# A change to a kernel

A Trainium2 kernel in raw Bass for eight cores. Each change is traced through the code before it is run; then its result is given, and at the end why.

## The inputs

From the reference program:

~~~python
D_MODEL = 1024
BATCH = 1
SEQ = 512
DEPTH = 1
GDN_HEADS = 4
GDN_DK = 64
GDN_DV = 64
GDN_CONV = 4
GDN_CHUNK = 64
MOBA_HEADS = 4
MOBA_HD = 64
MOBA_BLOCK = 256
MOBA_TOPK = 3
MOBA_QCHUNK = 32
MLA_HEADS = 4
MLA_Q_LORA = 192
MLA_KV_LORA = 128
MLA_NOPE = 64
MLA_ROPE = 32
MLA_V = 64
MLA_QBLOCK = 128
ROPE_THETA = 10000.0
S5_GROUP = 16
S5_GROUPS = 16
S5_WIDTH = S5_GROUP * S5_GROUPS
S5_STATE = 64
D_FF = 2816
FFN_CONV = 3
EPS = 1e-6
GDN_W = GDN_HEADS * GDN_DV
MOBA_W = MOBA_HEADS * MOBA_HD
MLA_W = MLA_HEADS * MLA_V
D_MIX = GDN_W + MOBA_W + MLA_W + S5_WIDTH
SPLITS = (GDN_HEADS * GDN_DK, GDN_HEADS * GDN_DK, GDN_W, GDN_W, GDN_HEADS, GDN_HEADS,
          MOBA_W, MOBA_W, MOBA_W,
          MLA_Q_LORA, MLA_KV_LORA, MLA_ROPE,
          S5_WIDTH)
N_IN = sum(SPLITS)
kernel_name = 'hymba_style_hybrid_trunk'
~~~

The reference program's inputs, by name, type and shape, before any split over the cores:

~~~text
x: float32 [1, 512, 1024]
norm1_g: float32 [1, 1024]
w_in: float32 [1, 1024, 2408]
gdn_conv_w: float32 [1, 4, 768]
gdn_a_log: float32 [1, 4]
gdn_dt_bias: float32 [1, 4]
gdn_norm_g: float32 [1, 64]
mla_q_norm_g: float32 [1, 192]
mla_w_uq: float32 [1, 192, 384]
mla_kv_norm_g: float32 [1, 128]
mla_w_ukv: float32 [1, 128, 512]
s5_lam_re: float32 [1, 16, 64]
s5_lam_im: float32 [1, 16, 64]
s5_b_re: float32 [1, 16, 64, 16]
s5_b_im: float32 [1, 16, 64, 16]
s5_c_re: float32 [1, 16, 16, 64]
s5_c_im: float32 [1, 16, 16, 64]
s5_d: float32 [1, 16, 16]
s5_log_dt: float32 [1, 16]
s5_glu_w: float32 [1, 256, 256]
s5_glu_b: float32 [1, 256]
w_out: float32 [1, 1024, 1024]
norm2_g: float32 [1, 1024]
ffn_w_up: float32 [1, 1024, 5632]
ffn_conv_w: float32 [1, 3, 5632]
ffn_w_down: float32 [1, 2816, 1024]
final_norm_g: float32 [1024]
~~~

## The kernel

This version passes the check below. Parts that the changes do not touch are left out, as marked.

~~~python
import math
from contextlib import ExitStack
import numpy as np
import concourse.bass as bass
from concourse import mybir
F32 = mybir.dt.float32
BF16 = mybir.dt.bfloat16
ALU = mybir.AluOpType
ACT = mybir.ActivationFunctionType
AX = mybir.AxisListType
CORES = 8
RING = 3
STRIP = 64
P = 128
L = 512
OWN = L // CORES
HALO = 2
WIN = OWN + HALO
W0 = L - WIN
PAD = WIN
D = 1024
KD = D // P
H = 4
HD = 64
PAIRS = H // 2
CH = 64
NCH = L // CH
QC = 2
QT = QC * CH
CONV = 4
QW = QT + CONV
LEVELS = 6
QLORA, KVLORA, ROPE, MLA_QK = 192, 128, 32, 96
G, GW, NS = 16, 16, 64
ST = G * NS // P
PROBS = 3
BLK = 4
DFF = 2816
JF = DFF // P
UPG = JF // 2
EPS = 1e-6
BIG = 1e30
ROUND = 1.5 * 2.0 ** 23
TWO_PI = (6.28125, 1.9350051879882812e-3, 3.0199159819567529e-7)
A_Q, A_K, A_V, A_Z, A_A, A_B, M_Q, M_K, M_V, C_Q, C_KV, C_KR, S_U = (
    0, 256, 512, 768, 1024, 1028, 1032, 1288, 1544, 1800, 1992, 2120, 2152)
MIX_ORDER = [6, 7, 2, 3, 4, 5, 0, 1]
FILL = ["bt", "lt0", "lt1", "lt2", "lt3", "uA", "uB", "z 0", "mk0", "z 1", "mk1", "su", "cq", "horner 0", "bu 0",
        "css", "zm", "bu 1", "kvss", "cqn 0", "scan 0", "mlaq", "mlak0", "mlak1", "y 0", "gelu 0",
        "mlavA", "mlavB", "glu 0", "glu 1", "score 0", "score 1", "diag 0", "score 2", "diag 1"]
LEAD = 0
PACE = (0.0, 0.114, 0.339, 0.424, 0.552, 0.625, 0.714, 0.803, 1.0)
CONSTS = [("ident", P), ("zeros", HALO), ("istack", CH), ("blockones", P), ("dmask", CH), ("level", LEVELS * CH),
          ("selbc", 2 * P), ("seltok", 16), ("scanmask", L), ("steps", P), ("ropec", L), ("ropes", L), ("bmask", 2),
          ("mask", L)]
# ... lines 56 to 59 left out
CONST_COLS = _at
VECS = [("n1", KD), ("n2", KD), ("conv", CONV * 6), ("qn", 2), ("kvn", 1), ("glub", 2), ("sd", 2), ("gn", 1), ("lre", ST),
# ... lines 62 to 66 left out
VEC_COLS = _at
UNIT = 4 * D
IN_UNITS = 6
U_TOK, U_LATE = 2, 5
U_OUT0 = IN_UNITS
U_FFN0 = U_OUT0 + 2
DPU = 4
DOWNS = -(-JF // DPU)
FFN_ORDER = [("up", 0), ("up", 1)]
for _n in range(DOWNS):
    FFN_ORDER += [("up", _g) for _g in (2 * _n + 2, 2 * _n + 3) if _g < UPG] + [("down", _n)]
UNITS = U_FFN0 + len(FFN_ORDER)
WARM = 3
WUQ, WUKV, WGLU = 2 * D, 3 * D, 3 * D + 512
def constants(core):
    c = np.zeros((P, CONST_COLS), np.float32)
    def put(name, a):
        c[:a.shape[0], CO[name]:CO[name] + a.shape[1]] = a
# ... lines 85 to 107 left out
    put("ropec", np.tile(np.concatenate([cos, cos]), (4, 1)))
    put("ropes", np.tile(np.concatenate([-sin, sin]), (4, 1)))
# ... lines 110 to 114 left out
def vectors(a):
    v = np.zeros((P, VEC_COLS), np.float32)
    def put(name, arr, row=0, col=0):
        v[row:row + arr.shape[0], VO[name] + col:VO[name] + col + arr.shape[1]] = arr
# ... lines 119 to 126 left out
    put("gn", np.tile(a["gdn_norm_g"][0][:, None], (2, 1)))
# ... lines 128 to 144 left out
    def cols(at, n, width=P):
        t = np.zeros((KD, P, width), np.float32)
        t[:, :, :n] = w_in[:, at:at + n].reshape(KD, P, n)
        return t.transpose(1, 0, 2).reshape(P, KD * width)
    misc = np.zeros((KD, P, P), np.float32)
    for at, col, n in ((0, C_KR, 32), (32, C_KR + 16, 16), (48, C_KR, 16), (64, A_A, 4), (96, A_B, 4)):
        misc[:, :, at:at + n] = w_in[:, col:col + n].reshape(KD, P, n)
    misc = misc.transpose(1, 0, 2).reshape(P, D)
# ... lines 153 to 155 left out
    both = np.concatenate([w_in[:, M_V:M_V + 256], w_in[:, S_U:S_U + 256]], 1)
# ... lines 157 to 161 left out
    swapped = np.concatenate([rot[:, :, 16:], rot[:, :, :16]], 2)
# ... lines 163 to 166 left out
    glu = a["s5_glu_w"][0].reshape(2, P, 256).transpose(1, 0, 2).reshape(P, 512)
# ... lines 168 to 176 left out
    for i, (part, n) in enumerate(FFN_ORDER):
        u[U_FFN0 + i] = (up if part == "up" else down)[n]
    return u
_INS = ["x", "norm1_g", "w_in", "gdn_conv_w", "gdn_a_log", "gdn_dt_bias", "gdn_norm_g", "mla_q_norm_g",
# ... lines 181 to 183 left out
def hybrid_core(nc, a):
    ctx = ExitStack()
    with ctx:
        def sb(name, shape, dt=F32):
            return ctx.enter_context(nc.sbuf_tensor(name, shape, dt))
        def sem(name):
            return ctx.enter_context(nc.semaphore(name))
        def sems(name):
            return [sem(f"{name}{p}") for p in range(PAIRS)]
# ... lines 193 to 196 left out
        rstd = sb("rstd", [P, L])
# ... lines 198 to 202 left out
        misc = sb("misc", [P, L])
# ... lines 204 to 207 left out
        gk, gv = ([gkv[:, 2 * j + p, :] for p in range(PAIRS)] for j in range(2))
# ... lines 209 to 211 left out
        GDN = 4 * 2 * L + 3 * L + 2 * 2 * QT
# ... lines 213 to 219 left out
        ckv = sb("ckv", [P, L])
        kvs = rstd
        cq = sb("cq", [P, 2, WIN])
        cqs = sb("cqs", [P, 2, WIN])
        su = sb("su", [P, 2, WIN])
        rot = sb("rot", [P, 2 * ST * P])
        rotc, rots = (rot[:, ST * P * r:ST * P * (r + 1)].rearrange("p (s t) -> p s t", s=ST) for r in range(2))
        S5T = 2 * ST * P
        magz = sb("magz", [P, ST, WIN])
        BC = 2 * ST * 2 * GW
        s5w = sb("s5w", [P, 3 * BC + 3 * ST * GW + 19 * ST])
        bbd, ct = (s5w[:, BC * n:BC * n + BC].rearrange("p (r s g c) -> p r s g c", r=2, s=ST, g=2) for n in range(2))
        bt = s5w[:, 2 * BC:3 * BC].rearrange("p (r f n) -> p r f n", r=2, f=2)
# ... lines 233 to 240 left out
        diag = sb("diag", [WIN, PROBS, WIN])
        smx = sb("smx", [WIN, 4, 2 * H])
        mix = sb("mix", [P, KD, WIN])
# ... lines 244 to 254 left out
        def frame(k, first=0, n=L):
            return hT[:, k, PAD + first:PAD + first + n]
        blocks_of, stack_of = [], []
        for p in range(PAIRS):
# ... lines 259 to 265 left out
            BLOCKED = at
# ... lines 267 to 284 left out
        prod = tmp.rearrange("p (m s t) -> p m s t", m=4, s=ST)
        zprod = tmp[:, 0:4 * L].rearrange("p (m s b c) -> p m s b c", m=4, s=ST // 2, b=BLK)
        rotated = s5buf[:, 0:2 * ST * WIN].rearrange("p (r n) -> p r n", r=2)
        apart = s5buf[:, 2 * ST * WIN:3 * ST * WIN].rearrange("p (f m t) -> p f m t", f=2, m=4)
        rot4 = rotated.rearrange("p r (s t) -> p r s t", s=ST)
        late = hT[:].rearrange("p k t -> p (k t)")
        k96 = late[0:MLA_QK, 0:H * L].rearrange("p (h t) -> p h t", h=H)
        mlav = late[:, H * L:H * L + D].rearrange("p (b n) -> p b n", b=BLK)
        prob = [late[0:WIN, H * L + D + L * b:H * L + D + L * b + L] for b in range(PROBS)]
        ropet = utok[:].rearrange("p b n -> p (b n)").rearrange("p (m t) -> p m t", m=2)
        x2T = utok[:].rearrange("p b n -> p (b n)")[:, 0:KD * WIN].rearrange("p (k t) -> p k t", k=KD)
        junk = mov[:].rearrange("p b n -> p (b n)")
        x2_squares = junk[:, 0:KD * WIN].rearrange("p (k t) -> p k t", k=KD)
        gain = rstd
        y_sb = gkv[:].rearrange("p j t -> p (j t)")[:, JF * OWN:JF * OWN + L]
        slots = [[ring[:, r, :]] for r in range(RING)] + [[late[:, 0:UNIT]], [rot[:], s5w[:, 0:2 * D]]]
        slots += [[arena[:, UNIT * n:UNIT * n + UNIT]] for n in range(4)]
        S_FRAME, S_S5, S_GDN, S_S5BUF = RING, RING + 1, RING + 2, RING + 5
        FFN_SLOTS = [S_S5, S_S5BUF, U_LATE % RING, S_GDN, S_GDN + 1, S_GDN + 2, S_FRAME, U_OUT0 % RING,
                     (U_OUT0 + 1) % RING]
        ps = ctx.enter_context(nc.psum_tensor("ps", [P, 8 * L], F32))
        def bank(b, n=L, at=0):
            return ps[:, b * L + at:b * L + at + n]
        both_parts = ps[:, 4 * L:8 * L].rearrange("p (h q c a i) -> p h q c a i", h=2, q=PAIRS, c=NCH // 2, a=2)
        beta_k = utok[:].rearrange("p b n -> p (b n)").rearrange("p (c a i) -> p c a i", c=NCH, a=2)
        YT = ps[0:CH, 2 * L:4 * L].rearrange("p (c n) -> p c n", c=NCH)
        WB = ps[:, 2 * L:4 * L]
# ... lines 312 to 316 left out
        tile_done = sem("tile_in_psum")
# ... lines 318 to 328 left out
        pre_ps, pre_act, pre_dve, late_ps, late_act, late_dve = (sems(n) for n in (
            "operands_in_psum", "operands_by_scalar", "operands_by_vector", "outputs_in_psum", "outputs_by_scalar",
            "outputs_by_vector"))
        K_NORMED, DECAY_ARG, BETA_K, LT_DONE, KW_KD_DONE, ATT_DONE, BETA_V = range(1, 8)
        K_SUMS, GAMMA, BETA, KK, KQ, V_TOKENS = range(1, 7)
        K_SQUARES, K_FACTOR, G_LAST, G_EXP, K_HALF, K_BLOCKS, DECAY = range(1, 8)
        U_W, W_T, TRANSITIONS, W_STATE, O_PS, O_T = range(1, 7)
        U_DONE, W_DONE, WT_DONE, PT_DONE, O_SQUARES, O_FACTOR = range(1, 7)
        V_NEW, O_SUMS, O_HALF, O_NORMED, MIXED = range(1, 6)
        GATE_LOGS, GAMMAS, LAST_LESS_GAMMA, BETA_DECAY = range(1, 5)
# ... lines 339 to 341 left out
        z_ready = sem("z_silu_ready")
        (s5_act, s5_dve, mag_ready, rot_ready, power_ready, bbd_ready, ct_ready, z_ps, z_used, zred_ready,
         bu_ps, rot_prod, rot_sum, apart_ready, unrot, xs_ready, y_ps, yd_ready, gelu_ready, glu_ps, glu_sig, s5mix,
         magz_ready) = (sem(n) for n in (
            "s5_by_scalar", "s5_by_vector", "decay_powers", "rotations", "powers", "b_blocks", "c_blocks",
            "block_states_ps", "block_states_used", "block_states", "bu_ps", "rotated_products",
            "rotated_sums", "inputs_apart", "unrotated_products", "states_ready", "y_ps", "y_plus_d", "gelu", "glu_ps",
            "glu_gate", "s5_mixed", "scan_decay"))
        (cq_fac, kv_fac, cq_ready, kv_ready, q_copied, krot, kcopy) = (
            sem(n) for n in ("cq_factor", "ckv_factor", "cq_normed", "ckv_normed", "mla_q_copied", "rope_key",
                             "rope_key_copied"))
# ... lines 353 to 359 left out
        x3_sq, x3_sum, x3_fac, y_ready = (sem(n) for n in ("x3_squares", "x3_sums", "x3_factor", "out_ready"))
        def C(name, w=None, lo=0, hi=P, off=0):
            return const[lo:hi, CO[name] + off:CO[name] + off + (w or dict(CONSTS)[name])]
        def V(name, col=0, n=1, lo=0, hi=P):
            return vec[lo:hi, VO[name] + col:VO[name] + col + n]
        ident, istack = C("ident"), C("istack")
        S = lambda k: s5p[:, k, :]
        def blocks(t, c):
            return t[:, c].rearrange("p a i -> p (a i)")
        def flat(t):
            return t.rearrange("p c i -> p (c i)")
        def half(t, e):
            return t[HD * e:HD * e + HD]
        def ps3(b, n=NCH, at=0):
            return bank(b, n * CH, at).rearrange("p (c i) -> p c i", c=n)
        PARTS = {n: 8 for n in ("misc", "k0", "v0", "k1", "v1", "ckv", "mk0", "mk1", "mvA", "mvB", "uA", "uB")}
        PARTS.update(q=2, su=2, zm=4, cq=2)
        SUB = {"misc": (0, 0), "k0": (0, 1), "v0": (0, 2), "k1": (0, 3), "v1": (1, 0), "q": (1, 1), "ckv": (1, 3),
               "mk0": (3, 0), "mk1": (3, 1), "su": (3, 2), "zm": (4, 0), "cq": (5, 0)}
        SILU = ["k0", "v0", "q", "k1", "v1"]
        SIDE = {"qss": 2, "tok": 3}
        def done(name):
            return (side_done[name], 1) if name in SIDE else (tile_done, TN[name] + 1)
        def used(name):
            return (side_used[name], 1) if name in SIDE else (tile_used[TN[name] % 2], TN[name] // 2 + 1)
        def tile_bank(name):
            return SIDE[name] if name in SIDE else TN[name] % 2
        slot_of = [u % RING if u < U_FFN0 else FFN_SLOTS[(u - U_FFN0) % len(FFN_SLOTS)] for u in range(UNITS)]
        turn = [slot_of[:u + 1].count(slot_of[u]) for u in range(UNITS)]
        def loaded(u):
            return slot_loaded[slot_of[u]], 16 * len(slots[slot_of[u]]) * turn[u]
        def slot(u):
            return slots[slot_of[u]][0]
        def weights_at(u, at, n):
            pieces = slots[slot_of[u]]
            piece, at = divmod(at, UNIT // len(pieces))
            return pieces[piece][:, at:at + n]
        def tile(name):
            return [("proj", (name, i)) for i in range(PARTS.get(name, 1))] + [("evac", name)]
        def steps(plan):
            out = []
            for name in plan:
                out += [(name.split()[0], int(name.split()[1]))] if " " in name else tile(name)
            return out
        def chain(p):
            levels = [(s, (p, l)) for l in range(1, LEVELS) for s in ("m1", "m2")]
            return ([("gkk", p), ("gkq", p), ("gv", p), ("m1", (p, 0))] + levels + [("yt", p), ("guw", p), ("gpt", p)]
                    + [("rec", (p, c)) for c in range(NCH - 1)] + [("gws", p), ("gfin", p), ("gout", p), ("gfac", p), ("gouT", p)])
        def woven(main, fill):
            out, n = [], 0
            for m, step in enumerate(main):
                out.append(step)
                part, rest = divmod((m + 1) / len(main) * (len(PACE) - 1), 1)
                part = int(part)
                share = PACE[part] + rest * (PACE[min(part + 1, len(PACE) - 1)] - PACE[part])
                upto = round(len(fill) * share)
                out += fill[n:upto]
                n = upto
            return out
        def side_by_side(first, second):
            out = []
            for m in range(max(len(first), len(second))):
                out += first[m:m + 1] + second[m:m + 1]
            return out
        ORDER = [("rms", 0)] + tile("misc")[:8] + [("s5coef", 0), ("rmssum", 0), ("evac", "misc"), ("norm", 0), ("rows", 0)]
        ORDER += tile("k0") + [("rows", 1)] + tile("v0") + [("rows", 2), ("s5tab", 0)] + tile("q")
        ORDER += [("rows", 3), ("silu", "k0"), ("silu", "v0"), ("silu", "q"), ("identity", 0)] + tile("k1") + tile("tok")
        ORDER += [("s5bar", 0)] + tile("v1")[:4] + [("gnorm", 0)] + tile("v1")[4:6] + tile("qss")[:1] + tile("v1")[6:]
        ORDER += [("gates", 0), ("evac", "qss"), ("s5mag", 0)] + tile("ckv")[:5]
        c0, c1 = chain(0), chain(1)
        ORDER += [c0[0]] + tile("ckv")[5:] + [("silu", "k1"), ("silu", "v1")] + tile("mvA")[:3] + [c0[1]]
        ORDER += tile("mvA")[3:] + [c0[2], ("s5pow", 0), ("gnorm", 1)] + tile("mvB")[:3] + [c0[3]] + tile("mvB")[3:5]
        ORDER += [("gates", 1)] + tile("mvB")[5:]
        fill = steps(FILL)
        for u in range(2 * H):
            fill += [("pt", u)]
            if u:
                fill += [("pv", u - 1)]
            if u == 1:
                fill += [("out", MIX_ORDER.index(6)), ("out", MIX_ORDER.index(7))]
            if u > 1 and u % 2:
                fill += [("out", MIX_ORDER.index(2 + u // 2 - 1))]
            if u + 3 < 2 * H:
                fill += [("score", u + 3)]
            if u + 2 < 2 * H:
                fill += [("diag", u + 2)]
        fill += [("pv", 2 * H - 1)]
        ORDER += woven(c0[4:4 + LEAD] + side_by_side(c0[4 + LEAD:], c1), fill)
        ORDER += [("out", MIX_ORDER.index(k)) for k in (0, 5, 1)]
        OUTS = [arg for step, arg in ORDER if step == "out"]
        TILES = [arg for step, arg in ORDER if step == "evac" and arg not in SIDE]
        TN = {n: i for i, n in enumerate(TILES)}
        UNIT_FREE = {0: [done("k1")], 1: [done("ckv")], 2: [done("uB")], 3: [done("su")], 4: [done("zm")],
                     5: [done("mlavB"), (glu_ps, 2)]}
        for n in range(2):
            UNIT_FREE[U_OUT0 + n] = [(out_done, max(i + 1 + (i == KD - 1) for i, k in enumerate(OUTS) if k // 4 == n))]
        for i, (part, n) in enumerate(FFN_ORDER):
            UNIT_FREE[U_FFN0 + i] = [(up_done if part == "up" else down_done, n + 1)]
        def slot_free(u):
            if turn[u] > 1:
                return UNIT_FREE[max(v for v in range(u) if slot_of[v] == slot_of[u])]
            first = {S_FRAME: [(pv_done, 2 * H)], S_S5: [(y_ps, 1)], S_S5BUF: [(y_ps, 1)]}
            first.update({S_GDN + n: [(late_dve[p], MIXED) for p in range(PAIRS)] for n in range(3)})
            return first.get(slot_of[u], [])
        def head_of(u):
            return u // H, u % H
        SCALE = (HD ** -0.5, MLA_QK ** -0.5)
# ... lines 467 to 469 left out
        for step, arg in ORDER:
# ... lines 471 to 484 left out
        def _(sp):
            sp.dma_start(n1[:], a["vectors"][:, 0:KD]).then_inc(s_n1, 16)
            for k in range(KD):
                sp.dma_start(frame(k), a["frame"][k]).then_inc(s_x[k], 16)
                if k == 0:
                    sp.dma_start(slot(0)[:, 0:D], a["weights"][0][:, 0:D]).then_inc(first_loaded[0], 16)
            sp.dma_start(vec[:], a["vectors"]).then_inc(s_vec, 16)
            for m in range(1, 3):
                sp.dma_start(slot(0)[:, D * m:D * m + D], a["weights"][0][:, D * m:D * m + D]).then_inc(first_loaded[m], 16)
            sp.dma_start(const[:], a["constants"]).then_inc(s_const, 16)
            sp.dma_start(slot(0)[:, 3 * D:], a["weights"][0][:, 3 * D:]).then_inc(loaded(0)[0], 16)
            for u in range(1, UNITS):
                for s, n in slot_free(u):
                    sp.wait_ge(s, n)
                if u == U_FFN0:
                    sp.wait_ge(krot, 1)
                    sp.dma_start(x2T.rearrange("p k t -> p (k t)"), a["window"]).then_inc(s_win, 16)
                pieces = slots[slot_of[u]]
                n = UNIT // len(pieces)
                for i, piece in enumerate(pieces):
                    m = n if u < UNITS - 1 else min(n, D * (JF - DPU * (DOWNS - 1)) - n * i)
                    if m > 0:
                        sp.dma_start(piece[:, 0:m], a["weights"][u][:, n * i:n * i + m]).then_inc(loaded(u)[0], 16)
                if u == U_FFN0 + len(FFN_SLOTS):
                    sp.wait_ge(kv_ready, 1)
                    for hf in range(2):
                        sp.dma_start(gain[OWN * hf:OWN * hf + OWN, :],
                                     a["gain"][:, L * hf:L * hf + L].broadcast_to([OWN, L])).then_inc(s_gain, 16)
            sp.wait_ge(y_ready, 1)
            for hf in range(2):
                sp.dma_start(a["out"][:, L * hf:L * hf + L], y_sb[OWN * hf:OWN * hf + OWN, :]).then_inc(s_store, 16)
            sp.wait_ge(s_store, 32)
        @block.tensor
        def _(pe):
            def mm(out, lhsT, rhs, start=True, stop=True):
                return pe.matmul(out, lhsT, rhs, start=start, stop=stop)
            def strips(out, lhsT, rhs, start=True, stop=True):
                for at in range(0, lhsT.shape[-1], STRIP):
                    ins = mm(out[at:at + STRIP], lhsT[:, at:at + STRIP], rhs, start, stop)
                return ins
            def weights_of(name):
                if name in ("misc", "k0", "v0"):
                    pe.wait_ge(first_loaded[SUB[name][1]], 16)
                elif name in SUB:
                    pe.wait_ge(*loaded(SUB[name][0]))
                elif name in ("mvA", "mvB", "uA", "uB"):
                    pe.wait_ge(*loaded(U_TOK))
            def project(name, i):
                b, ins = tile_bank(name), None
                if i == 0:
                    weights_of(name)
                    if name not in SIDE and TN[name] >= 2:
                        pe.wait_ge(*used(TILES[TN[name] - 2]))
                if name in ("misc", "k0", "v0", "k1", "v1", "ckv", "mk0", "mk1"):
                    u, sub = SUB[name]
# ... lines 540 to 606 left out
            def inverse_transposed(p, l, key):
                s = stack_of[p]
                pe.wait_ge(x_ready[p], l + 1)
                if wide_free[key]:
                    pe.wait_ge(*wide_free[key])
                for c in range(NCH):
                    ins = pe.transpose(YT[:, c, :], s["X"][:, c], ident)
                ins.then_inc(yt_ps[p], 1)
            def col(p, c, w=CH, at=0):
                return bank(4 + p, w, at + w * c)
            mixed = {6: (s5mix, 1), 7: (s5mix, 2), 0: (late_dve[0], MIXED), 1: (late_dve[1], MIXED)}
            mixed.update({2 + pr: (attmix, pr + 1) for pr in range(4)})
            for step, arg in ORDER:
# ... lines 620 to 777 left out
                elif step == "glu" and arg == 0:
                    pe.wait_ge(gelu_ready, 2)
                    pe.wait_ge(*loaded(U_LATE))
                    for f in range(2):
                        w = slot(U_LATE)[:, WGLU + P * f:WGLU + P * f + P]
                        w1 = slot(U_LATE)[:, WGLU + 256 + P * f:WGLU + 256 + P * f + P]
                        strips(bank(7, WIN, WIN * f), w, su[:, 0], True, False)
                        strips(bank(7, WIN, WIN * f), w1, su[:, 1], False, True).then_inc(glu_ps, 1)
                elif step == "out":
                    k = MIX_ORDER[arg]
                    if arg == OUTS[0]:
                        pe.wait_ge(*last)
                    pe.wait_ge(*mixed[k])
                    pe.wait_ge(*loaded(U_OUT0 + arg // 4))
                    for m in range(KD):
                        w = slot(U_OUT0 + arg // 4)[:, D * (arg % 4) + P * m:D * (arg % 4) + P * m + P]
# ... lines 794 to 797 left out
                elif step == "score":
                    u = arg
                    m, h = head_of(u)
                    if u == 0:
                        pe.wait_ge(masks16, 2)
                        pe.wait_ge(yd_ready, 2)
                        pe.wait_ge(*used("mk1"))
                        pe.wait_ge(*used("zm"))
                    if u == 1:
                        pe.wait_ge(glu_sig, 2)
                    if u == H:
                        pe.wait_ge(*used("mlak1"))
                        pe.wait_ge(*used("mlaq"))
                        pe.wait_ge(krot, 1)
                        pe.wait_ge(kcopy, H - 1)
                    if u >= 2:
                        pe.wait_ge(p_exp, u - 1)
                    if m == 0:
# ... lines 816 to 821 left out
                elif step == "pt":
                    u = arg
                    pe.wait_ge(diag_ready, u + 1)
                    if u == 0:
                        pe.wait_ge(*used(TILES[-2]))
                        pe.wait_ge(*used(TILES[-1]))
                    else:
                        pe.wait_ge(pT_ready, u)
# ... lines 830 to 832 left out
                elif step == "pv":
# ... lines 834 to 837 left out
                    if u == 0:
                        pe.wait_ge(*used("mvB"))
                    if u == H:
                        pe.wait_ge(*used("mlavB"))
# ... lines 842 to 863 left out
            def halves(lhsT, rhs, start, stop):
                for hf in range(2):
                    ins = mm(bank(0)[OWN * hf:OWN * hf + OWN], lhsT, rhs[hf], start, stop)
                return ins
            def down_part(n, u):
                pe.wait_ge(*loaded(u))
                if n == 0:
                    for k in range(4):
                        for hf in range(2):
                            mm(bank(0, P, P * k)[OWN * hf:OWN * hf + OWN], x2T[:, 4 * hf + k, HALO:WIN], ident, k == 0, False)
                for j in range(DPU * n, min(DPU * n + DPU, JF)):
                    if j % 2 == 0:
                        pe.wait_ge(g_ready, j // 2 + 1)
                    ins = halves(g_all[:, j], [weights_at(u, D * (j % DPU) + L * hf, L) for hf in range(2)], False,
                                 j == JF - 1)
                ins.then_inc(down_done, 1)
# ... lines 880 to 888 left out
            def link(ins):
                chain_n[0] += 1
                ins.then_inc(act_step, 1)
                act.wait_ge(act_step, chain_n[0])
            def use_ln_exp():
                act.preload_act_table_set("natural_log_exp_and_others")
            use_ln_exp()
            act.wait_ge(cleared, 5)
            def inverse_blocks(p):
                for e in range(2):
                    act.activation(half(blocks_of[p]["Y"], e)[:, :, e, :], YT[:, :, CH * e:CH * e + CH],
                                   ACT.Copy).then_inc(invT_ready[p], 1)
# ... lines 901 to 1128 left out
            def tile_of(g, m):
                return m // 2 * JF + 2 * g + m % 2
# ... lines 1131 to 1146 left out
        def _(dve):
            chain_n = [0]
            def link(ins):
                chain_n[0] += 1
                ins.then_inc(dve_step, 1)
                dve.wait_ge(dve_step, chain_n[0])
            def taps(dst, b, at, col, name):
                for tap, back in ((2, 1), (1, 2), (0, 3)):
                    n = dst.shape[1]
                    skip = max(0, back - at)
                    src = k0_raw[:, 0:n - skip] if name == "k0" else bank(b, n - skip, at + skip - back)
                    ins = dve.scalar_tensor_tensor(dst[:, skip:], src,
                                                   V("conv", 6 * tap + col), dst[:, skip:], ALU.mult, ALU.add)
                    if back < 3:
                        link(ins)
                return ins
            def tokc(q, p, e=None):
                v = tok[:] if e is None else tok[64 * e:64 * e + 64]
                return v[:, :, q, p:p + 1].broadcast_to([P if e is None else 64, NCH, CH])
            conv_n = 0
            for step, arg in ORDER:
# ... lines 1168 to 1230 left out
                elif step == "evac":
# ... lines 1232 to 1245 left out
                    elif name in ("v0", "k1", "v1"):
                        p, j = int(name[1]), "qkv".index(name[0])
                        conv_n += 1
                        dve.wait_ge(conv0, conv_n)
                        taps((gk if j == 1 else gv)[p], b, 0, 2 * j + p, name).then_inc(free, 1)
                    elif name == "q":
                        conv_n += PAIRS
# ... lines 1253 to 1256 left out
                    elif name == "qss":
                        dve.wait_ge(*used(name))
                        dve.tensor_tensor(gq[:], gq[:], gqs[:], ALU.mult).then_inc(q_ready, 1)
                    elif name == "tok":
                        dve.wait_ge(*done(name))
                        dve.tensor_copy(tok[:].rearrange("p c q r -> p (c q r)"), bank(b, 8 * NCH)).then_inc(free, 1)
                    elif name == "mlaq":
                        dve.wait_ge(q_copied, H)
                        r1, r2 = ropet[:, 0, 0:WIN], ropet[:, 1, 0:WIN]
                        dve.tensor_tensor(r1, bank(b, WIN, 2 * WIN), C("ropec", WIN, off=W0), ALU.mult)
                        link(dve.tensor_tensor(r2, bank(b, WIN, 3 * WIN), C("ropes", WIN, off=W0), ALU.mult))
                        for h in range(H):
                            ins = dve.tensor_tensor(q96[HD:MLA_QK, h], r1[32 * h:32 * h + 32], r2[32 * h:32 * h + 32], ALU.add)
                        ins.then_inc(free, 1)
                        dve.wait_ge(*used(name))
                        dve.tensor_tensor(ropet[0:32, 0], misc[0:32], C("ropec", hi=32), ALU.mult)
                        link(dve.tensor_tensor(ropet[0:32, 1], misc[32:64], C("ropes", lo=32, hi=64), ALU.mult))
                        dve.tensor_tensor(k96[HD:MLA_QK, 0], ropet[0:32, 0], ropet[0:32, 1], ALU.add).then_inc(krot, 1)
                elif step == "rows" and arg == 1:
                    dve.wait_ge(row_act, 1)
                    dve.wait_ge(cleared, 5)
                    dve.scalar_tensor_tensor(gate_arg, gate_arg, 0.0, gate_log, ALU.max, ALU.add).then_inc(row_dve, 1)
                    dve.wait_ge(row_dve, GATE_LOGS)
                    link(dve.tensor_scalar(rA, gate_arg[0:4], aneg[64:68], -1.0, ALU.mult, ALU.mult))
                    dve.wait_ge(s_const, 16)
                    dve.tensor_tensor_scan(rows[0:4, :], C("scanmask", hi=4), rA, 0.0, ALU.mult, ALU.add).then_inc(row_dve, 1)
                    dve.wait_ge(row_dve, GAMMAS)
                    gam = rows[0:4, :].rearrange("p (c i) -> p c i", c=NCH)
                    dve.tensor_tensor(rD.rearrange("p (c i) -> p c i", c=NCH),
                                      gam[:, :, CH - 1:CH].broadcast_to([4, NCH, CH]), gam, ALU.subtract).then_inc(row_dve, 1)
                elif step == "rows" and arg == 3:
                    dve.wait_ge(row_act, 2)
                    dve.tensor_tensor(rows[64:68, :], rC, rB, ALU.mult).then_inc(row_dve, 1)
                elif step == "gates":
# ... lines 1291 to 1293 left out
                    dve.tensor_tensor(gk[p], gk[p], flat(s["U"]), ALU.mult).then_inc(pre_dve[p], 1)
                    dve.wait_ge(*used("tok"))
                    dve.wait_ge(pre_ps[p], GAMMA)
                    dve.wait_ge(pre_act[p], G_EXP)
                    link(dve.tensor_tensor(s["DT"], ps3(6 + p), tokc(0, p), ALU.subtract))
                    dve.scalar_tensor_tensor(s["DT"], s["DT"], 0.0, C("dmask").unsqueeze(1).broadcast_to([P, NCH, CH]),
                                             ALU.min, ALU.add).then_inc(pre_dve[p], 1)
                    dve.wait_ge(pre_dve[p], K_NORMED)
                    dve.wait_ge(pre_ps[p], BETA)
# ... lines 1303 to 1377 left out
                elif step == "gouT":
# ... lines 1379 to 1381 left out
                    dve.scalar_tensor_tensor(mix[:, p], bank(4 + p, WIN, P + QT - WIN), V("gn"), gz[:, p], ALU.mult,
                                             ALU.mult).then_inc(late_dve[p], 1)
                elif step == "z":
                    dve.wait_ge(z_ps, arg + 1)
# ... lines 1386 to 1405 left out
                        ins = dve.tensor_tensor(prod[:, m, mine], bu[r], t[:, mine, 0:WIN], ALU.mult)
                    ins.then_inc(rot_prod, 1)
                elif step == "scan":
                    dve.wait_ge(rot_sum, 1)
                    dve.wait_ge(magz_ready, 1)
                    mz = magz[:].rearrange("p s t -> p (s t)")
                    for r in range(2):
                        ins = dve.tensor_tensor_scan(rotated[:, r], mz, rotated[:, r], 0.0, ALU.mult, ALU.add)
                    link(ins)
                    for m, (r, t) in enumerate(((0, rotc), (1, rots), (0, rots), (1, rotc))):
                        ins = dve.tensor_tensor(prod[:, m], rot4[:, r], t[:, :, 0:WIN], ALU.mult)
                    ins.then_inc(unrot, 1)
                elif step == "y":
                    dve.wait_ge(y_ps, 1)
                    for f in range(2):
                        dve.scalar_tensor_tensor(su[:, f], su[:, f], V("sd", f), bank(6, WIN, WIN * f), ALU.mult,
                                                 ALU.add).then_inc(yd_ready, 1)
                elif step == "glu" and arg:
                    for f in range(2):
                        dve.wait_ge(glu_sig, f + 1)
                        dve.tensor_tensor(mix[:, 6 + f], su[:, f], gate[:, f], ALU.mult).then_inc(s5mix, 1)
                elif step == "cqn":
                    dve.wait_ge(cq_fac, 1)
                    dve.scalar_tensor_tensor(cq[:, 0], cq[:, 0], V("qn"), cqs[:, 0], ALU.mult, ALU.mult).then_inc(cq_ready, 1)
                    dve.scalar_tensor_tensor(cq[0:64, 1], cq[0:64, 1], V("qn", 1, hi=64), cqs[0:64, 0], ALU.mult,
                                             ALU.mult).then_inc(cq_ready, 1)
                    dve.wait_ge(kv_fac, 1)
                    dve.scalar_tensor_tensor(ckv[:], ckv[:], V("kvn"), kvs[:], ALU.mult, ALU.mult).then_inc(kv_ready, 1)
                elif step == "score":
                    u = arg
# ... lines 1436 to 1479 left out
        def _(pool):
            chain_n = [0]
            def link(ins):
                chain_n[0] += 1
                ins.then_inc(pool_step, 1)
                pool.wait_ge(pool_step, chain_n[0])
            def copy(out, src):
                return pool.tensor_scalar(out, src, 1.0, 0.0, ALU.mult, ALU.add)
# ... lines 1488 to 1502 left out
            for step, arg in ORDER:
# ... lines 1504 to 1572 left out
                elif step == "bu" and arg:
# ... lines 1574 to 1583 left out
                    pool.tensor_tensor(rot4[:, 0, :, 0], rot4[:, 0, :, 0], x0[:, 2], ALU.add)
                    pool.tensor_tensor(rot4[:, 1, :, 0], rot4[:, 1, :, 0], x0[:, 4], ALU.add).then_inc(rot_sum, 1)
                elif step == "scan":
                    pool.wait_ge(unrot, 1)
                    pool.tensor_tensor(prod[:, 0], prod[:, 0], prod[:, 1], ALU.add).then_inc(xs_ready, 1)
                    pool.tensor_tensor(prod[:, 2], prod[:, 2], prod[:, 3], ALU.subtract).then_inc(xs_ready, 1)
                elif step == "evac" and arg == "mlaq":
                    pool.wait_ge(xs_ready, 2)
                    pool.wait_ge(krot, 1)
                    for h in range(1, H):
                        copy(k96[HD:MLA_QK, h], k96[HD:MLA_QK, 0]).then_inc(kcopy, 1)
                        pool.wait_ge(kcopy, h)
def kernel(**inputs):
    import numpy as _np
    import concourse.bacc as _bacc
    from concourse.bass_utils import run_bass_kernel_spmd as _run
    a = {n: _np.asarray(inputs[n]) for n in _INS}
    nc = _bacc.Bacc("TRN2", target_bir_lowering=False, num_devices=1)
    shared = {"weights": weight_units(a), "vectors": vectors(a), "gain": _np.ascontiguousarray(a["final_norm_g"][None, :])}
    x = _np.concatenate([_np.zeros((L - OWN, D), _np.float32), a["x"][0]])
    maps = []
    for core in range(CORES):
        frame = x[OWN * core:OWN * core + L]
        maps.append(dict(shared, frame=_np.ascontiguousarray(frame.T.reshape(KD, P, L)),
                         window=_np.ascontiguousarray(frame[W0:].T.reshape(KD, P, WIN).transpose(1, 0, 2).reshape(P, KD * WIN)),
                         constants=constants(core)))
    aps = {n: nc.dram_tensor(n, arr.shape, F32, kind="ExternalInput").ap() for n, arr in maps[0].items()}
    aps["out"] = nc.dram_tensor("out", (OWN, D), F32, kind="ExternalOutput").ap()
    hybrid_core(nc, aps)
    r = _run(nc, maps, core_ids=list(range(CORES)))
    return _np.concatenate([r.results[c]["out"] for c in range(CORES)])[None]
~~~

## The check

Each version is built for the chip and then run in the instruction-level simulator with its race detector on. The run must end, and the outputs must be finite and agree with the reference within bounds. A version can fail by a data race, a semaphore race, a deadlock, NaN or inf, wrong values, a read of memory that it has not written, or a refusal by the build. The simulator fills memory that was never written with NaN and refuses most reads of bytes that still belong to an earlier tile. The race detector takes semaphore waits and drains, with what follows from them, as order. Queue order serves between TensorE's matmuls and transposes, except in the row-tile case below; on another engine it does not order a compute instruction's write after an earlier compute instruction's read, whatever the distance. It also counts as data races, when nothing orders them, two engines on one PSUM bank and 32-partition quadrant, reads included; two matmuls from different row tiles of one tiling mode into one bank and quadrant; and two Pool instructions in which different Q7 cores both read or both write the same 16 partitions, the cores being counted from each operand's start partition. A wait on an engine's compute instruction covers its earlier compute instructions. Most reads of SBUF or PSUM bytes last written under another tensor's name are refused, padding included.

## Change 1, to the kernel above

~~~diff
--- before.py
+++ after.py
@@ -44,12 +44,18 @@
 TWO_PI = (6.28125, 1.9350051879882812e-3, 3.0199159819567529e-7)
 A_Q, A_K, A_V, A_Z, A_A, A_B, M_Q, M_K, M_V, C_Q, C_KV, C_KR, S_U = (
     0, 256, 512, 768, 1024, 1028, 1032, 1288, 1544, 1800, 1992, 2120, 2152)
-MIX_ORDER = [6, 7, 2, 3, 4, 5, 0, 1]
-FILL = ["bt", "lt0", "lt1", "lt2", "lt3", "uA", "uB", "z 0", "mk0", "z 1", "mk1", "su", "cq", "horner 0", "bu 0",
-        "css", "zm", "bu 1", "kvss", "cqn 0", "scan 0", "mlaq", "mlak0", "mlak1", "y 0", "gelu 0",
-        "mlavA", "mlavB", "glu 0", "glu 1", "score 0", "score 1", "diag 0", "score 2", "diag 1"]
-LEAD = 0
-PACE = (0.0, 0.114, 0.339, 0.424, 0.552, 0.625, 0.714, 0.803, 1.0)
+MIX_ORDER = [0, 1, 6, 7, 2, 3, 4, 5]
+WEAVE = """
+m1.0.1 bt gkk.1 lt0 m2.0.1 lt1 uA:4 gkq.1 uA m1.0.2 lt2 gv.1 lt3 krope.0 uB:2 m2.0.2 uB:2 m1.1.0 uB:2
+m1.0.3 uB:2 m1.1.1 z.0 su m2.0.3 m2.1.1 z.1 mk0:2 m1.0.4 horner.0 m1.1.2 mk0:2 m2.0.4 mk0:1 m2.1.2 mk0:2
+m1.0.5 mk0:1 m1.1.3 cq m2.0.5 css m2.1.3 bu.0 yt.0 kvss m1.1.4 bu.1 zm:1 guw.0 zm:1 m2.1.4 zm:1 gpt.0 zm m1.1.5 scan.0 rec.0.0 mk1:2
+m2.1.5 scan.1 rec.0.1 mk1:1 yt.1 scan.2 mk1:1 rec.0.2 mk1:1 cqn.0 guw.1 rec.0.3 mk1:1 rec.0.4 mk1:2 rec.0.5 mlaq gpt.1 y.0 rec.0.6 gelu.0 mlak0 rec.1.0
+mlak1 rec.1.1 kcopy.0 glu.0 glu.1 mlavA gws.0 rec.1.2 mlavB gfin.0 rec.1.3 gout.0 score.0 rec.1.4 gfac.0
+score.1 rec.1.5 gouT.0 score.2 diag.0 rec.1.6 out.2 gws.1 out.3 gfin.1 gout.1 gfac.1
+pt.0 diag.1 score.3 out.0 pt.1 pv.0 gouT.1 diag.2 score.4 out.1 pt.2 pv.1 diag.3 score.5
+pt.3 pv.2 diag.4 score.6 out.4 pt.4 pv.3 diag.5 score.7 out.5
+pt.5 pv.4 diag.6 pt.6 pv.5 diag.7 pt.7 pv.6 out.6 pv.7 out.7
+"""
 CONSTS = [("ident", P), ("zeros", HALO), ("istack", CH), ("blockones", P), ("dmask", CH), ("level", LEVELS * CH),
           ("selbc", 2 * P), ("seltok", 16), ("scanmask", L), ("steps", P), ("ropec", L), ("ropes", L), ("bmask", 2),
           ("mask", L)]
@@ -296,11 +302,12 @@
         junk = mov[:].rearrange("p b n -> p (b n)")
         x2_squares = junk[:, 0:KD * WIN].rearrange("p (k t) -> p k t", k=KD)
         gain = rstd
+        swapped = mix[0:32].rearrange("p k t -> p (k t)")[:, 0:L]
         y_sb = gkv[:].rearrange("p j t -> p (j t)")[:, JF * OWN:JF * OWN + L]
         slots = [[ring[:, r, :]] for r in range(RING)] + [[late[:, 0:UNIT]], [rot[:], s5w[:, 0:2 * D]]]
         slots += [[arena[:, UNIT * n:UNIT * n + UNIT]] for n in range(4)]
         S_FRAME, S_S5, S_GDN, S_S5BUF = RING, RING + 1, RING + 2, RING + 5
-        FFN_SLOTS = [S_S5, S_S5BUF, U_LATE % RING, S_GDN, S_GDN + 1, S_GDN + 2, S_FRAME, U_OUT0 % RING,
+        FFN_SLOTS = [S_S5, S_S5BUF, U_LATE % RING, S_GDN, S_GDN + 1, S_GDN + 2, U_OUT0 % RING, S_FRAME,
                      (U_OUT0 + 1) % RING]
         ps = ctx.enter_context(nc.psum_tensor("ps", [P, 8 * L], F32))
         def bank(b, n=L, at=0):
@@ -342,11 +349,11 @@
         z_ready = sem("z_silu_ready")
         (s5_act, s5_dve, mag_ready, rot_ready, power_ready, bbd_ready, ct_ready, z_ps, z_used, zred_ready,
          bu_ps, rot_prod, rot_sum, apart_ready, unrot, xs_ready, y_ps, yd_ready, gelu_ready, glu_ps, glu_sig, s5mix,
-         magz_ready) = (sem(n) for n in (
+         magz_ready, scanned) = (sem(n) for n in (
             "s5_by_scalar", "s5_by_vector", "decay_powers", "rotations", "powers", "b_blocks", "c_blocks",
             "block_states_ps", "block_states_used", "block_states", "bu_ps", "rotated_products",
             "rotated_sums", "inputs_apart", "unrotated_products", "states_ready", "y_ps", "y_plus_d", "gelu", "glu_ps",
-            "glu_gate", "s5_mixed", "scan_decay"))
+            "glu_gate", "s5_mixed", "scan_decay", "states_scanned"))
         (cq_fac, kv_fac, cq_ready, kv_ready, q_copied, krot, kcopy) = (
             sem(n) for n in ("cq_factor", "ckv_factor", "cq_normed", "ckv_normed", "mla_q_copied", "rope_key",
                              "rope_key_copied"))
@@ -396,60 +403,34 @@
             return pieces[piece][:, at:at + n]
         def tile(name):
             return [("proj", (name, i)) for i in range(PARTS.get(name, 1))] + [("evac", name)]
-        def steps(plan):
-            out = []
-            for name in plan:
-                out += [(name.split()[0], int(name.split()[1]))] if " " in name else tile(name)
-            return out
-        def chain(p):
-            levels = [(s, (p, l)) for l in range(1, LEVELS) for s in ("m1", "m2")]
-            return ([("gkk", p), ("gkq", p), ("gv", p), ("m1", (p, 0))] + levels + [("yt", p), ("guw", p), ("gpt", p)]
-                    + [("rec", (p, c)) for c in range(NCH - 1)] + [("gws", p), ("gfin", p), ("gout", p), ("gfac", p), ("gouT", p)])
-        def woven(main, fill):
-            out, n = [], 0
-            for m, step in enumerate(main):
-                out.append(step)
-                part, rest = divmod((m + 1) / len(main) * (len(PACE) - 1), 1)
-                part = int(part)
-                share = PACE[part] + rest * (PACE[min(part + 1, len(PACE) - 1)] - PACE[part])
-                upto = round(len(fill) * share)
-                out += fill[n:upto]
-                n = upto
-            return out
-        def side_by_side(first, second):
-            out = []
-            for m in range(max(len(first), len(second))):
-                out += first[m:m + 1] + second[m:m + 1]
-            return out
+        def planned(text):
+            steps, parts = [], {}
+            for word in text.split():
+                name, _, n = word.partition(":")
+                step, *args = name.split(".")
+                if args:
+                    args = tuple(int(x) for x in args)
+                    steps.append((step, args[0] if len(args) == 1 else args))
+                    continue
+                first, whole = parts.get(name, 0), PARTS.get(name, 1)
+                parts[name] = min(first + int(n or whole), whole)
+                steps += [("proj", (name, i)) for i in range(first, parts[name])]
+                if parts[name] == whole:
+                    steps.append(("evac", name))
+            return steps
         ORDER = [("rms", 0)] + tile("misc")[:8] + [("s5coef", 0), ("rmssum", 0), ("evac", "misc"), ("norm", 0), ("rows", 0)]
         ORDER += tile("k0") + [("rows", 1)] + tile("v0") + [("rows", 2), ("s5tab", 0)] + tile("q")
         ORDER += [("rows", 3), ("silu", "k0"), ("silu", "v0"), ("silu", "q"), ("identity", 0)] + tile("k1") + tile("tok")
         ORDER += [("s5bar", 0)] + tile("v1")[:4] + [("gnorm", 0)] + tile("v1")[4:6] + tile("qss")[:1] + tile("v1")[6:]
         ORDER += [("gates", 0), ("evac", "qss"), ("s5mag", 0)] + tile("ckv")[:5]
-        c0, c1 = chain(0), chain(1)
-        ORDER += [c0[0]] + tile("ckv")[5:] + [("silu", "k1"), ("silu", "v1")] + tile("mvA")[:3] + [c0[1]]
-        ORDER += tile("mvA")[3:] + [c0[2], ("s5pow", 0), ("gnorm", 1)] + tile("mvB")[:3] + [c0[3]] + tile("mvB")[3:5]
+        ORDER += [("gkk", 0)] + tile("ckv")[5:] + [("silu", "k1"), ("silu", "v1")] + tile("mvA")[:3] + [("gkq", 0)]
+        ORDER += tile("mvA")[3:] + [("gv", 0), ("s5pow", 0), ("gnorm", 1)] + tile("mvB")[:3] + [("m1", (0, 0))] + tile("mvB")[3:5]
         ORDER += [("gates", 1)] + tile("mvB")[5:]
-        fill = steps(FILL)
-        for u in range(2 * H):
-            fill += [("pt", u)]
-            if u:
-                fill += [("pv", u - 1)]
-            if u == 1:
-                fill += [("out", MIX_ORDER.index(6)), ("out", MIX_ORDER.index(7))]
-            if u > 1 and u % 2:
-                fill += [("out", MIX_ORDER.index(2 + u // 2 - 1))]
-            if u + 3 < 2 * H:
-                fill += [("score", u + 3)]
-            if u + 2 < 2 * H:
-                fill += [("diag", u + 2)]
-        fill += [("pv", 2 * H - 1)]
-        ORDER += woven(c0[4:4 + LEAD] + side_by_side(c0[4 + LEAD:], c1), fill)
-        ORDER += [("out", MIX_ORDER.index(k)) for k in (0, 5, 1)]
+        ORDER += planned(WEAVE)
         OUTS = [arg for step, arg in ORDER if step == "out"]
         TILES = [arg for step, arg in ORDER if step == "evac" and arg not in SIDE]
         TN = {n: i for i, n in enumerate(TILES)}
-        UNIT_FREE = {0: [done("k1")], 1: [done("ckv")], 2: [done("uB")], 3: [done("su")], 4: [done("zm")],
+        UNIT_FREE = {0: [done("k1")], 1: [done("ckv")], 2: [done("uB")], 3: [done("mk1")], 4: [done("zm")],
                      5: [done("mlavB"), (glu_ps, 2)]}
         for n in range(2):
             UNIT_FREE[U_OUT0 + n] = [(out_done, max(i + 1 + (i == KD - 1) for i, k in enumerate(OUTS) if k // 4 == n))]
@@ -459,7 +440,7 @@
             if turn[u] > 1:
                 return UNIT_FREE[max(v for v in range(u) if slot_of[v] == slot_of[u])]
             first = {S_FRAME: [(pv_done, 2 * H)], S_S5: [(y_ps, 1)], S_S5BUF: [(y_ps, 1)]}
-            first.update({S_GDN + n: [(late_dve[p], MIXED) for p in range(PAIRS)] for n in range(3)})
+            first.update({S_GDN + n: [(late_dve[p], MIXED) for p in range(1 if n == 0 else PAIRS)] for n in range(3)})
             return first.get(slot_of[u], [])
         def head_of(u):
             return u // H, u % H
@@ -497,7 +478,7 @@
                 for s, n in slot_free(u):
                     sp.wait_ge(s, n)
                 if u == U_FFN0:
-                    sp.wait_ge(krot, 1)
+                    sp.wait_ge(*used("mlaq"))
                     sp.dma_start(x2T.rearrange("p k t -> p (k t)"), a["window"]).then_inc(s_win, 16)
                 pieces = slots[slot_of[u]]
                 n = UNIT // len(pieces)
@@ -808,8 +789,7 @@
                     if u == H:
                         pe.wait_ge(*used("mlak1"))
                         pe.wait_ge(*used("mlaq"))
-                        pe.wait_ge(krot, 1)
-                        pe.wait_ge(kcopy, H - 1)
+                        pe.wait_ge(kcopy, H)
                     if u >= 2:
                         pe.wait_ge(p_exp, u - 1)
                     if m == 0:
@@ -1268,10 +1248,10 @@
                         for h in range(H):
                             ins = dve.tensor_tensor(q96[HD:MLA_QK, h], r1[32 * h:32 * h + 32], r2[32 * h:32 * h + 32], ALU.add)
                         ins.then_inc(free, 1)
-                        dve.wait_ge(*used(name))
-                        dve.tensor_tensor(ropet[0:32, 0], misc[0:32], C("ropec", hi=32), ALU.mult)
-                        link(dve.tensor_tensor(ropet[0:32, 1], misc[32:64], C("ropes", lo=32, hi=64), ALU.mult))
-                        dve.tensor_tensor(k96[HD:MLA_QK, 0], ropet[0:32, 0], ropet[0:32, 1], ALU.add).then_inc(krot, 1)
+                elif step == "krope":
+                    dve.tensor_tensor(swapped, misc[32:64], C("ropes", lo=32, hi=64), ALU.mult)
+                    link(dve.tensor_tensor(misc[0:32], misc[0:32], C("ropec", hi=32), ALU.mult))
+                    dve.tensor_tensor(misc[0:32], misc[0:32], swapped, ALU.add).then_inc(krot, 1)
                 elif step == "rows" and arg == 1:
                     dve.wait_ge(row_act, 1)
                     dve.wait_ge(cleared, 5)
@@ -1406,15 +1386,18 @@
                         ins = dve.tensor_tensor(prod[:, m, mine], bu[r], t[:, mine, 0:WIN], ALU.mult)
                     ins.then_inc(rot_prod, 1)
                 elif step == "scan":
-                    dve.wait_ge(rot_sum, 1)
-                    dve.wait_ge(magz_ready, 1)
-                    mz = magz[:].rearrange("p s t -> p (s t)")
-                    for r in range(2):
-                        ins = dve.tensor_tensor_scan(rotated[:, r], mz, rotated[:, r], 0.0, ALU.mult, ALU.add)
-                    link(ins)
-                    for m, (r, t) in enumerate(((0, rotc), (1, rots), (0, rots), (1, rotc))):
-                        ins = dve.tensor_tensor(prod[:, m], rot4[:, r], t[:, :, 0:WIN], ALU.mult)
-                    ins.then_inc(unrot, 1)
+                    if arg == 0:
+                        dve.wait_ge(rot_sum, 1)
+                        dve.wait_ge(magz_ready, 1)
+                        mz = magz[:].rearrange("p s t -> p (s t)")
+                        for r in range(2):
+                            dve.tensor_tensor_scan(rotated[:, r], mz, rotated[:, r], 0.0, ALU.mult,
+                                                   ALU.add).then_inc(scanned, 1)
+                    else:
+                        dve.wait_ge(scanned, 2)
+                        both = ((0, 0, rotc), (1, 1, rots)) if arg == 1 else ((2, 0, rots), (3, 1, rotc))
+                        for m, r, t in both:
+                            dve.tensor_tensor(prod[:, m], rot4[:, r], t[:, :, 0:WIN], ALU.mult).then_inc(unrot, 1)
                 elif step == "y":
                     dve.wait_ge(y_ps, 1)
                     for f in range(2):
@@ -1584,15 +1567,17 @@
                     pool.tensor_tensor(rot4[:, 0, :, 0], rot4[:, 0, :, 0], x0[:, 2], ALU.add)
                     pool.tensor_tensor(rot4[:, 1, :, 0], rot4[:, 1, :, 0], x0[:, 4], ALU.add).then_inc(rot_sum, 1)
                 elif step == "scan":
-                    pool.wait_ge(unrot, 1)
-                    pool.tensor_tensor(prod[:, 0], prod[:, 0], prod[:, 1], ALU.add).then_inc(xs_ready, 1)
-                    pool.tensor_tensor(prod[:, 2], prod[:, 2], prod[:, 3], ALU.subtract).then_inc(xs_ready, 1)
-                elif step == "evac" and arg == "mlaq":
-                    pool.wait_ge(xs_ready, 2)
+                    if arg:
+                        pool.wait_ge(unrot, 2 * arg)
+                        m, op = ((0, ALU.add), (2, ALU.subtract))[arg - 1]
+                        pool.tensor_tensor(prod[:, m], prod[:, m], prod[:, m + 1], op).then_inc(xs_ready, 1)
+                        pool.wait_ge(xs_ready, arg)
+                elif step == "kcopy":
                     pool.wait_ge(krot, 1)
-                    for h in range(1, H):
-                        copy(k96[HD:MLA_QK, h], k96[HD:MLA_QK, 0]).then_inc(kcopy, 1)
-                        pool.wait_ge(kcopy, h)
+                    pool.wait_ge(*done("mlaq"))
+                    for h in range(H):
+                        copy(k96[HD:MLA_QK, h], misc[0:32]).then_inc(kcopy, 1)
+                        pool.wait_ge(kcopy, h + 1)
 def kernel(**inputs):
     import numpy as _np
     import concourse.bacc as _bacc
~~~

### Trace

**Step 1. Hunks in order.**
- `MIX_ORDER` becomes [0,1,6,7,2,3,4,5]. `FILL`, `LEAD` and `PACE` give way to the explicit list `WEAVE`.
- `swapped` is a view of `mix[0:32]`, 512 columns.
- `FFN_SLOTS` swaps S_FRAME and ring slot 0.
- New semaphore `scanned`.
- `planned` replaces `chain`, `woven`, `side_by_side` and `steps`.
- `UNIT_FREE[3]` becomes `done("mk1")`; slot S_GDN waits on pair 0 only.
- The SP wait before the x2T load becomes `used("mlaq")`.
- PE at u == H waits `kcopy` ≥ 4.
- DVE key rotation moves to `krope`, in `misc` and `swapped`.
- `scan` becomes three steps on DVE and two on Pool.
- `kcopy` becomes its own Pool step with four copies from `misc`.

**Step 2. Does `WEAVE` finish each tile before the next begins?** PARTS counts: uA 4 then the rest; uB 2+2+2+2; mk0 2+2+1+2+1 = 8; zm 1+1+1+rest = 4; mk1 2+1+1+1+1+2 = 8. No other tile's `proj` falls inside any of these runs, so banks TN % 2 alternate as `project` assumes with its wait on `used(TILES[TN[name] - 2])`. The last two tiles are mlavA and mlavB, which `pt` 0 waits for. Each `evac` appears once.

**Step 3. Is any chain step missing or reversed?** Pair 0 after ("m1",(0,0)): m1/m2 for levels 1–5, yt, guw, gpt, rec 0–6, gws, gfin, gout, gfac, gouT. Pair 1: gkk, gkq, gv, m1.1.0, levels 1–5, yt, guw, gpt, rec 0–6 and the same tail. All are present and ordered. The interleaving of the two pairs is the old one, except that gpt.1 moves from after rec.0.3 to after rec.0.5.

**Step 4. Attention order.** prob and diag hold three heads. score.3 follows pt.0, score.4 follows pt.1, score.7 follows pt.4; diag.3 follows pt.0, diag.7 follows pt.4. `pt` u waits `diag_ready` u+1, and diag.u precedes pt.u for every u. `score` waits `p_exp` u-1, the exponential of head u-2, which is earlier in the list. All engines walk one list and the waits printed here point backward, so no cycle appears.

**Step 5. Output steps and slots.** OUTS = [2,3,0,1,4,5,6,7], that is k = 6,7,0,1,2,3,4,5. out.2 and out.3 follow glu.1; out.0 follows gouT.0 (late_dve[0]); out.1 follows gouT.1. `UNIT_FREE[6]`: i = 0..3 gives `out_done` ≥ 4; `UNIT_FREE[7]`: 8 + 1 = 9. The bank lines of `out` and the definition of `last` are left out; by the old pacing out was already issued before gws.1, so its place in the chain is not newly early. weight_units, which would lay the rows out by `MIX_ORDER`, is left out in part.

**Step 6. Weight ring.** Unit 3 holds su, mk0 and mk1. mk1 is now the last reader, and PE matmuls complete in program order, so `done("mk1")` covers the other two. Unit 5 loads after `done("uB")`, and its first user cq follows uB. Unit 6 waits mk1, unit 7 waits zm: both precede every `out`. FFN unit 6 now takes ring slot 0, where turn is 4, so it waits `UNIT_FREE[6]`; FFN unit 7 takes S_FRAME and waits `pv_done` 8. `slot_of` and `turn` are derived from the list. No deadlock.

**Step 7. S_GDN freed by pair 0 alone?** GDN = 4096 + 1536 + 512 = 6144 columns. Two pairs fill 12288 and slot S_GDN is 0:4096; S_GDN+1 (4096:8192) straddles and still waits for both. The layout loop is partly left out, but these sizes agree with pair 0 first. `late_dve[0]` ≥ MIXED is the end of pair 0's chain, the gouT write that reads the final PSUM result.

**Step 8. `krope` on DVE.** The first op reads misc[32:64] and ropes[32:64], both in quadrant 1, and writes mix[0:32] (528 columns available, 512 used). The second reads misc[0:32] and ropec[0:32], both in quadrant 0. `link` waits on the second and thereby covers the first, so the third op's reads of `swapped` and misc are ordered. mix is written before it is read, under its own name. The misc data and constants: DVE waited `row_act` and `s_const` at rows 1, far earlier.

**Step 9. Later writes of mix against krope's read.** Queue order does not order a DVE write after an earlier DVE read. The scratch touches all eight columns. DVE's own glu and gouT writes come after many linked instructions, for instance `link(dve.tensor_tensor(r2, ...))` in mlaq, and a wait on one covers the earlier krope ops. Heads written elsewhere follow later DVE work through `diag_ready`-style chains. Closed for the printed lines.

**Step 10. `kcopy` on Pool.** It needs the rotated key and a free hT. `krot` ≥ 1 covers all three DVE ops; `done("mlaq")` covers the PE reads of hT, since mk1's eighth part comes before mlaq in PE order. Each copy reads misc[0:32] and writes k96[64:96], SBUF to SBUF. Are the Q7 cores ordered against earlier full-width Pool work? The Trainium skill's GPSIMD page says consecutive Pool instructions are no barrier between cores. scan now ends in `pool.wait_ge(xs_ready, arg)`, and each copy waits `kcopy` h+1. Heads 0..3 bring the count to 4, and PE waits for 4.

**Step 11. Was `krot` protecting anything else?** x2T aliases ropet. The new wait `used("mlaq")` is incremented by the last q96 add, and so covers all reads of r1 and r2. The key rotation no longer uses ropet. PE reads of utok precede mlaq, whose completion DVE inherited through `q_copied`. Closed.

**Step 12. `scan`.** scan.0: two in-place scans raise `scanned` to 2. scan.1 waits 2 and writes prod 0 and 1, raising `unrot` to 2; scan.2 writes prod 2 and 3, to 4. Pool waits 2 for prod 0 + prod 1 and 4 for prod 2 − prod 3. Increments come in one engine's order, so each threshold has one meaning. prod's old Pool readers ended before `rot_sum`, awaited in scan.0. PE's y follows scan.2.

**Step 13. Moved z and bu.** bu.1 now precedes gpt.0, where the old pacing put it just after. Their banks and waits are left out; y.0 (bank 6) and glu (bank 7) keep their places after gpt.1 and rec.1.1. This stays an open, modest risk.

**Step 14. Weighing.** No printed line yields a fault. The riskiest new access is kcopy's read of misc and write into hT's bytes, closed by `pool.wait_ge(krot, 1)` and `pool.wait_ge(*done("mlaq"))`. A PSUM race from the moved bu steps is the main remaining doubt. The forecast is a pass.

Verdict before the run: it passes the check (chance of passing: 77 in 100).

### Result

The version passed the check. It also gave the right result on a Trainium2 chip.

## Why change 1 passed

A near version failed with a data race:

~~~text
RaceCondition: Serialization hazard (Pool instruction with Q7 core 4 writing SBUF partitions 64-79 then Pool instruction with Q7 core 0 writing SBUF partitions 64-79): the earlier instruction is Pool instruction #118 and engine Pool is only synchronized with Pool instructions through #116 when the current instruction issues; two Q7 cores both reading, or both writing, the same 16 SBUF partitions at the same time can corrupt data and hang the Pool engine (seen on trn2 hardware). Make the Pool engine wait for the earlier instruction's completion before it issues the current one.
Earlier instruction:
[cut]
~~~

From that version to this one:

~~~diff
--- before.py
+++ after.py
@@ -303,4 +303,5 @@
         x2_squares = junk[:, 0:KD * WIN].rearrange("p (k t) -> p k t", k=KD)
         gain = rstd
+        swapped = mix[0:32].rearrange("p k t -> p (k t)")[:, 0:L]
         y_sb = gkv[:].rearrange("p j t -> p (j t)")[:, JF * OWN:JF * OWN + L]
         slots = [[ring[:, r, :]] for r in range(RING)] + [[late[:, 0:UNIT]], [rot[:], s5w[:, 0:2 * D]]]
@@ -487,5 +488,5 @@
                         sp.dma_start(piece[:, 0:m], a["weights"][u][:, n * i:n * i + m]).then_inc(loaded(u)[0], 16)
                 if u == U_FFN0 + len(FFN_SLOTS):
-                    sp.wait_ge(krot, 1)
+                    sp.wait_ge(kv_ready, 1)
                     for hf in range(2):
                         sp.dma_start(gain[OWN * hf:OWN * hf + OWN, :],
@@ -1249,7 +1250,7 @@
                         ins.then_inc(free, 1)
                 elif step == "krope":
-                    dve.tensor_tensor(rstd[0:32], misc[32:64], C("ropes", lo=32, hi=64), ALU.mult)
+                    dve.tensor_tensor(swapped, misc[32:64], C("ropes", lo=32, hi=64), ALU.mult)
                     link(dve.tensor_tensor(misc[0:32], misc[0:32], C("ropec", hi=32), ALU.mult))
-                    dve.tensor_tensor(misc[0:32], misc[0:32], rstd[0:32], ALU.add).then_inc(krot, 1)
+                    dve.tensor_tensor(misc[0:32], misc[0:32], swapped, ALU.add).then_inc(krot, 1)
                 elif step == "rows" and arg == 1:
                     dve.wait_ge(row_act, 1)
@@ -1571,4 +1572,5 @@
                         m, op = ((0, ALU.add), (2, ALU.subtract))[arg - 1]
                         pool.tensor_tensor(prod[:, m], prod[:, m], prod[:, m + 1], op).then_inc(xs_ready, 1)
+                        pool.wait_ge(xs_ready, arg)
                 elif step == "kcopy":
                     pool.wait_ge(krot, 1)
~~~

The easiest place to break was the key copy on Pool. The subtract in `scan` 2 writes `prod[:, 2]` from partition 0 over 128 partitions; each `kcopy` instruction writes `k96[HD:MLA_QK, h]`, starting at partition 64. Cores are counted from the operand's start, so partitions 64-79 belong to core 4 in the first and core 0 in the second. The deciding rule comes from the message: two cores must not write the same 16 partitions unless a wait or an explicit drain on Pool first covers the earlier instruction. The GPSIMD page likewise says consecutive Pool instructions are no barrier.

The near version's message fits this pair: core 4, then core 0, both writing 64-79, with Pool synchronized only through #116. The printed part names no source line, but the count fits: the `unrot` waits carry Pool only through the add that raises `rot_sum`, which matches #116, and `scan` then issues two more, the subtract second, which matches #118; the later instruction is the first copy. The fourth hunk adds the missing line, `pool.wait_ge(xs_ready, arg)`. Neither `krot` (DVE) nor `done("mlaq")` (PE, with `y.0` later in the list) covers it.

Before the change, `pool.wait_ge(xs_ready, 2)` ahead of the copies did this work; change 1 removes that block and moves the wait into `scan`. Among the copies, `pool.wait_ge(kcopy, h + 1)` orders each before the next. The version also gave the right result on the chip.

The trace in hindsight. The forecast was right, and step 10 decided it, closing the Q7 hazard with `pool.wait_ge(xs_ready, arg)`. Three steps hold false words. Step 4, "All engines walk one list", is too wide: SP walks the weight units and waits through `slot_free`. Step 3, "the old one, except that gpt.1 moves": all seven pair-1 `rec` steps shift too; rec.1.0 followed rec.0.4 and now follows rec.0.6, and rec.1.2 stood before gws.0 and now after it. Step 13, "just after": by the old pacing bu.1 came after gpt.0, m1.1.5 and rec.0.0. Step 14 ranks the right instruction first, the copy, but omits the wait on `xs_ready` from its closing lines. Steps 5, 7, 9, 12 and 13 leaned in part on left-out lines; the pass settles the bu PSUM doubt for the simulator's check.

To carry over. When Pool work moves to a new step and its waits are split up, compare the start partitions of neighbouring Pool operands, and check that a Pool wait on the earlier instruction still stands wherever different Q7 cores would write the same 16 partitions.
